# A change to a kernel

A Trainium2 kernel in raw Bass. Each change is traced through the code before it is run; then its result is given, and at the end why.

## The inputs

From the reference program:

~~~python
D_MODEL = 1024
BATCH = 1
SEQ = 128
DEPTH = 2
DEC_BATCH = 1
DEC_SEQ = 512
PAST_LEN = 256
GRID_W = 64
HEAD_DIM = 64
W_A = D_MODEL // 4
W_B = D_MODEL // 2
W_C = D_MODEL - W_A - W_B
H_A = W_A // HEAD_DIM
HD_A = HEAD_DIM
RWKV_DECAY_LORA = 64
RWKV_ICLR_LORA = 64
RWKV_GATE_LORA = 128
DECAY_SCALE = 0.606531
H_B = W_B // HEAD_DIM
DV = HEAD_DIM
DK = HEAD_DIM // 2
ROPE_PAIRS = DK // 4
ROPE_BASE = 10000.0
Q_BLOCK = 128
LRU_BW = HEAD_DIM
LRU_BLOCKS = W_C // LRU_BW
CONV_W = 4
CONV_LEFT = 2
LRU_C = 8.0
PEER_HEADS = 8
PEER_N_KEYS = 128
PEER_TOPK = 16
PEER_DQ = 256
N_EXPERTS = PEER_N_KEYS ** 2
PEER_BLOCK = 128
D_IN = 3 * W_A + 3 * W_B + 2 * W_C
SPLIT_POINTS = (W_A, 2 * W_A, 3 * W_A, 3 * W_A + W_B, 3 * W_A + 2 * W_B, 3 * W_A + 3 * W_B, 3 * W_A + 3 * W_B + W_C)
RMS_EPS = 1e-6
GN_EPS = 64e-5
kernel_name = 'hybrid_diffusion_rwkv7_diffattn_rglru_peer_step'
~~~

The reference program's inputs, by name, type and shape:

~~~text
x_prompt: float32 [1, 128, 1024]
x_sample: float32 [1, 512, 1024]
c: float32 [1, 1024]
cache_k: float32 [1, 2, 8, 256, 64]
cache_v: float32 [1, 2, 8, 256, 64]
state_rwkv: float32 [1, 2, 2, 4, 64, 64]
state_lru: float32 [1, 2, 2, 256]
c_ctx: float32 [1024]
mod_w: float32 [2, 1024, 6144]
mod_b: float32 [2, 6144]
norm1_g: float32 [2, 1024]
norm2_g: float32 [2, 1024]
w_in: float32 [2, 1024, 2816]
w_out: float32 [2, 1024, 1024]
rwkv_w0: float32 [2, 2, 256]
rwkv_wA: float32 [2, 2, 1024, 64]
rwkv_wB: float32 [2, 2, 64, 256]
rwkv_a0: float32 [2, 2, 256]
rwkv_aA: float32 [2, 2, 1024, 64]
rwkv_aB: float32 [2, 2, 64, 256]
rwkv_gA: float32 [2, 1024, 128]
rwkv_gB: float32 [2, 128, 256]
rwkv_kk: float32 [2, 256]
rwkv_ka: float32 [2, 256]
rwkv_rk: float32 [2, 4, 64]
rwkv_ln_g: float32 [2, 256]
diff_lq1: float32 [2, 32]
diff_lk1: float32 [2, 32]
diff_lq2: float32 [2, 32]
diff_lk2: float32 [2, 32]
diff_subln_g: float32 [2, 64]
lru_conv_w: float32 [2, 4, 256]
lru_conv_b: float32 [2, 256]
lru_wa: float32 [2, 2, 4, 64, 64]
lru_ba: float32 [2, 2, 256]
lru_wx: float32 [2, 2, 4, 64, 64]
lru_bx: float32 [2, 2, 256]
lru_lambda: float32 [2, 2, 256]
peer_wq: float32 [2, 1024, 2048]
peer_keys: float32 [2, 8, 2, 128, 128]
peer_u: float32 [2, 16384, 1024]
peer_v: float32 [2, 16384, 1024]
final_norm_g: float32 [1024]
~~~

## The kernel

This version passes the check below. Parts that the changes do not touch are left out, as marked.

~~~python
import itertools
from contextlib import ExitStack
import numpy as np
import concourse.bass as bass
from concourse import mybir
F32 = mybir.dt.float32
# ... lines 7 to 12 stand in the diff
P = 128
D = 1024
DEPTH = 2
NS = 512
NPR = 128
NT = NS + NPR
TILES = NT // P
PAST = 256
GRID_W = 64
KC = D // P
HD = 64
CA = 2
HA = 4
HB = 8
CB = 4
DK = 32
CC = 2
DECAY_SCALE = 0.606531
CH = 64
PH = 8
TOPK = 16
NKEY = 128
# ... lines 35 to 45 left out
for _n, _w in (("ident", P), ("ones", P), ("bones", P), ("iota", P), ("perm", P), ("maskF", P), ("maskB", P),
# ... lines 47 to 58 left out
class Counter:
    def __init__(self, eng, sem):
        self.eng, self.sem, self.n = eng, sem, 0
    def did(self, inst):
        inst.then_inc(self.sem, 1)
        self.n += 1
    def wait(self):
        self.eng.wait_ge(self.sem, self.n)
    def upto(self, n):
        self.eng.wait_ge(self.sem, n)
    def then(self, inst):
        self.did(inst)
        self.wait()
# ... lines 72 to 96 left out
    def sb(self, st, name, shape, dt=F32):
        self.n += 1
        return st.enter_context(self.nc.sbuf_tensor(f"{name}_{self.n}", shape, dt))
class LayerVectors:
# ... lines 101 to 110 left out
    def shifts(self, ve):
# ... lines 112 to 114 left out
        mod_shifts(g, self.c, g.modE[:, bass.ds(self.l * 2 * KC, 2 * KC), :], 0, 2 * KC, (0, "n1", 1))
    def products(self, ve):
        g, c = self.g, self.c
        lq = self.v("lq").rearrange("p (a k) -> p a k", a=4)
        for i in range(2):
            c.then(ve.tensor_tensor(g.tiny[:, 8:8 + DK], lq[:, 2 * i, :], lq[:, 2 * i + 1, :], ALU.mult))
            c.then(ve.tensor_reduce(g.tiny[:, i:i + 1], g.tiny[:, 8:8 + DK], AX.X, ALU.add))
    def exps(self, act):
# ... lines 123 to 126 left out
        nc.scalar.activation(g.nsp2[:, :], self.v("lam"), ACT.Exp, scale=-1.0).then_inc(self.lam_exp, 1)
        act.wait_ge(self.lam_exp, 1)
        nc.scalar.activation(g.nsp[:, :], g.nsp2[:, :], ACT.Ln, bias=1.0).then_inc(self.sp, 1)
    def scalars(self, ve):
        g, c, v = self.g, self.c, self.v
        ve.wait_ge(self.ex, 1)
        c.then(ve.tensor_tensor(g.lam[:, 0:1], g.tiny[:, 2:3], g.tiny[:, 3:4], ALU.subtract))
        c.then(ve.tensor_tensor(g.lam[:, 0:1], g.lam[:, 0:1], v("laminit"), ALU.add))
        c.then(ve.tensor_scalar(g.lam[:, 1:2], g.lam[:, 0:1], -1.0, None, ALU.mult))
        c.then(ve.tensor_scalar(g.lam[:, 2:3], v("laminit"), -1.0, 1.0, ALU.mult, ALU.add))
        c.then(ve.tensor_tensor(g.lam[:, 3:4], g.lam[:, 2:3], v("sub"), ALU.mult))
        c.then(ve.tensor_scalar(g.omka[:, :], v("ka"), -1.0, 1.0, ALU.mult, ALU.add))
        ve.wait_ge(self.sp, 1)
        c.then(ve.tensor_scalar(g.nsp[:, :], g.nsp[:, :], -LRU_C, None, ALU.mult))
# ... lines 141 to 146 left out
def gemm(g, name, weights, n_out, R, SR, rhs, take, source, prefetch=None):
    nc = g.nc
    w_in = [g.sem(f"{name}_w_loaded{i}") for i in range(R)]
    w_hi, w_lo, ready, taken = (g.sem(f"{name}_{x}") for x in ("w_high", "w_low", "sums_ready", "sums_taken"))
    with ExitStack() as st, nc.Block() as block:
        before = source(st)
# ... lines 153 to 165 left out
        def _(act):
            act.sem_inc(ready, SR)
            def high(i, j):
# ... lines 169 to 171 left out
                nc.scalar.activation(hi[:, j % SR, :, :], raw[:, j, :, :], ACT.Copy).then_inc(w_hi, 1)
# ... lines 173 to 182 left out
        def _(pe):
# ... lines 184 to 188 left out
            def column(i, j):
                pe.wait_ge(w_lo, i * R + (j + 1 + R))
                pe.wait_ge(taken, i * R + (j + 1))
# ... lines 192 to 209 left out
        def _(ve):
            ve.sem_inc(taken, R)
            def low(i, j):
# ... lines 213 to 215 left out
                ve.tensor_tensor(lo[:, s, :, :], raw[:, j, :, :], hi[:, s, :, :].bitcast(F32), ALU.subtract).then_inc(w_lo, 1)
            def turn(i, last):
                for j in range(R):
                    ve.wait_ge(ready, i * R + (j + 1 + SR))
                    take(ve, i * R + j, g.ps[:, 2 * j:2 * j + 2, 0:H2]).then_inc(taken, 1)
# ... lines 221 to 235 left out
class Modulation:
    def __init__(self, g, st, weights, out, n, ring, name="mod"):
# ... lines 238 to 242 left out
        self.used, self.row, self.turned, self.taken = (
# ... lines 244 to 261 left out
    def turn(self, pe, i):
        pe.wait_ge(self.row, i + 1)
        if i >= 1:
            pe.wait_ge(self.taken, i)
# ... lines 266 to 269 left out
    def take_row(self, act, i):
# ... lines 271 to 273 left out
        self.g.nc.scalar.activation(self.rows[:, i % 2, :], self.g.ps[:, 5 + i % 2, :], ACT.Copy).then_inc(self.row, 1)
    def take_columns(self, act, i):
        n = MP // P
        act.wait_ge(self.turned, i + 1)
        self.g.nc.scalar.activation(self.out[:, i * n:(i + 1) * n, :], self.g.ps[:, 7, 0:2 * n], ACT.Copy).then_inc(self.taken, 1)
# ... lines 279 to 318 left out
def mod_shifts(g, c, products, first, n, norm):
    v, ve = g.v, c.eng
    c.then(ve.tensor_tensor(g.modT[:, first:first + n, :], products,
                            v("mod_b", first, first + n).unsqueeze(2).broadcast_to([P, n, 2]), ALU.add))
    i, name, part = norm
    c.then(ve.tensor_scalar(g.gain[:, i, :, :], g.modT[:, part * KC:(part + 1) * KC, :], 1.0, None, ALU.add))
    c.then(ve.tensor_tensor(g.gain[:, i, :, :], g.gain[:, i, :, :], v(name).unsqueeze(2).broadcast_to([P, KC, 2]), ALU.mult))
def norm_programs(g, st, name, out, gain, shift, squares, low=None, kept=None, roots=None, chunks=None):
    nc = g.nc
    sq_ready, sum_ready, r_ready, steps = (g.sem(f"{name}_{x}") for x in ("squared", "summed", "root", "steps"))
    log_ready, scaled, normed, lowed = (g.sem(f"{name}_{x}") for x in ("log", "scaled", "normed", "low"))
# ... lines 330 to 335 left out
    def scalar(act):
# ... lines 337 to 339 left out
        nc.scalar.activation(rs[:, 0, :], rs[:, 1, :], ACT.Exp, scale=-0.5).then_inc(r_ready, 1)
        for kc in range(KC):
            act.wait_ge(scaled, kc + 1)
            for c, (a, b) in enumerate(((0, NS), (NS, NT))):
                last = nc.scalar.activation(raw(kc)[:, a:b], raw(kc)[:, a:b], ACT.Identity,
                                            scale=gain(kc, c), bias=shift(kc, c) if shift else 0.0)
            last.then_inc(normed, 1)
            if low is not None:
                act.wait_ge(normed, 2 * kc + 1)
                nc.scalar.activation(out[:, kc, :], raw(kc), ACT.Copy).then_inc(normed, 1)
# ... lines 350 to 355 left out
    def vector(ve):
        c = Counter(ve, steps)
        ve.wait_ge(sum_ready, KC)
        c.did(ve.tensor_scalar(rs[:, 0, :], g.flat[:, 0:NT], 1.0 / D, RMS_EPS, ALU.mult, ALU.add))
        ve.wait_ge(r_ready, 1)
        def lower(kc):
            ve.wait_ge(normed, 2 * kc + 2)
            ve.tensor_tensor(low[:, kc, :], raw(kc), out[:, kc, :].bitcast(F32), ALU.subtract).then_inc(lowed, 1)
        for kc in range(KC):
            if low is not None and kept is None and kc >= 3:
                ve.wait_ge(lowed, kc - 2)
            ve.tensor_tensor(raw(kc), g.xT[:, kc, :], rs[:, 0, :], ALU.mult).then_inc(scaled, 1)
# ... lines 368 to 373 left out
def split_programs(g, name, src, hi, lo):
    nc = g.nc
    high, low = g.sem(f"{name}_high"), g.sem(f"{name}_low")
    def highs(act, chunks):
        for kc in chunks:
            nc.scalar.activation(hi[:, kc, :], src[:, kc, :], ACT.Copy).then_inc(high, 1)
    def lows(ve, chunks):
        for kc in chunks:
            ve.wait_ge(high, kc + 1)
            ve.tensor_tensor(lo[:, kc, :], src[:, kc, :], hi[:, kc, :].bitcast(F32), ALU.subtract).then_inc(low, 1)
    first, rest = range(KC // 2), range(KC // 2, KC)
    return {"scalar_first": lambda act: highs(act, first), "scalar": lambda act: highs(act, rest), "tensor": lambda pe: None,
            "vector_first": lambda ve: lows(ve, first), "vector": lambda ve: lows(ve, rest), "chunk_low": low}
# ... lines 387 to 391 left out
class Recurrence:
# ... lines 393 to 401 left out
        self.last = g.sb(st, "last", [P, 2, CC])
# ... lines 403 to 419 left out
    def convolve(self, ve, k, c):
        w = lambda j: self.g.v("convw", 2 * j + c, 2 * j + c + 1)
        x, o = self.g.proj[:, X0 + c, :], self.xc[c]
        k.then(ve.tensor_scalar(o, x, w(2), self.g.v("convb", c, c + 1), ALU.mult, ALU.add))
        for j in (0, 1, 3):
# ... lines 425 to 431 left out
            k.wait()
# ... lines 433 to 444 left out
    def on_scalar(self, act, column, taken, vectors):
        nc, v = self.g.nc, self.g.v
        sums = self.g.flat[:, 1024 * PROJ_RING:1024 * PROJ_RING + NT]
        if column == 4:
            act.wait_ge(taken, 4)
# ... lines 450 to 459 left out
        for u, first in enumerate(self.GATE_COLUMN):
# ... lines 461 to 468 left out
            if column == first + 1:
# ... lines 470 to 473 left out
                nc.scalar.activation(self.a[u], ga, ACT.Exp, scale=decay).then_inc(self.a_steps, 1)
                nc.scalar.activation(self.h[u], ga, ACT.Tanh, scale=decay).then_inc(self.a_steps, 1)
    def a_steps_of(self, u, root):
        before = [x for x in range(4) if self.GATE_COLUMN[x] + 1 <= self.GATE_COLUMN[u] + (2 if root else 1)]
        roots = [x for x in range(4) if self.GATE_COLUMN[x] + 3 <= self.GATE_COLUMN[u] + (3 if root else 1)]
        return 2 * len(before) + len(roots)
    def on_vector(self, ve, k, column, taken):
        v = self.g.v
        if column in (2, 3):
            ve.wait_ge(taken, column - 1)
            self.convolve(ve, k, column - 2)
        for u, first in enumerate(self.GATE_COLUMN):
# ... lines 486 to 488 left out
            if column == first + 4:
                k.wait()
                ve.wait_ge(self.a_steps, self.a_steps_of(u, True))
                k.then(ve.tensor_tensor(gi, ga, gi, ALU.mult))
# ... lines 493 to 498 left out
                k.wait()
                e = NT - 1 if dr == 0 else NS
                ve.tensor_copy(self.last[:, dr, c:c + 1], h[:, e:e + 1]).then_inc(self.finished, 1)
                if dr:
                    ve.wait_ge(self.gel, c + 1)
                    ve.wait_ge(self.finished, u + 1)
                    k.then(ve.tensor_tensor(h, h, self.h[u - 1], ALU.add))
                    x = self.g.proj[:, G0 + c, :]
                    k.did(ve.tensor_tensor(x, x, h, ALU.mult))
        for u, first in enumerate(self.GATE_COLUMN):
            c, dr = divmod(u, 2)
            ga, gi, a, h = self.ga[u], self.gi[u], self.a[u], self.h[u]
            if column == first + 2:
                ve.wait_ge(self.a_steps, self.a_steps_of(u, False))
                k.then(ve.tensor_tensor(ga, a, a, ALU.mult))
                k.then(ve.scalar_tensor_tensor(h, ga, 1.0, h, ALU.add, ALU.mult))
                ve.tensor_scalar(ga, h, -1.0, None, ALU.mult).then_inc(self.roots_in, 1)
                k.did(ve.tensor_tensor(gi, gi, self.xc[c], ALU.mult))
def proj_stage(g, l):
# ... lines 518 to 520 left out
    w_hi, w_lo, ready, taken, steps = (g.sem(f"proj_{x}") for x in ("w_high", "w_low", "sums_ready", "sums_taken", "lru_steps"))
    vt_ready, vt_taken = g.sem("vtok_ready"), g.sem("vtok_taken")
    loaded, rot, cosd, sind, added = (g.sem(f"rope_{x}") for x in ("consts_loaded", "rotated", "cos_done", "sin_done", "added"))
    with ExitStack() as st, nc.Block() as block:
# ... lines 525 to 551 left out
        def _(pool):
            lru.zero_weights(pool)
            pool.wait_ge(loaded, 32)
            pool.wait_ge(taken, NPROJ)
# ... lines 556 to 573 left out
        def _(act):
            def high(n):
                act.wait_ge(w_in[n % W], 16 * (n // W + 1))
                slot_free(act, n)
                nc.scalar.activation(hi[:, n % W, :, :], raw[:, n % W, :, :], ACT.Copy).then_inc(w_hi, 1)
# ... lines 579 to 584 left out
            for n in range(NPROJ):
                lru.on_scalar(act, n, taken, vectors)
# ... lines 587 to 590 left out
        def _(pe):
# ... lines 592 to 604 left out
            for n in range(R, NPROJ):
                pe.wait_ge(w_lo, n + 1)
                pe.wait_ge(taken, n - R + 1)
# ... lines 608 to 613 left out
            def rotate(c):
                if c == 0:
                    pe.wait_ge(loaded, 32)
                    pe.wait_ge(taken, NPROJ)
# ... lines 618 to 620 left out
            for i in range(NV):
                pe.wait_ge(w_lo, NPROJ + 2 * i + 2)
                at = value_slots(i)[1]
                for t in range(TILES):
                    n = i * TILES + t
                    bank = n % (2 * R)
                    if n < 2 * R:
                        pe.wait_ge(taken, NPROJ - R + bank // 2 + 1)
# ... lines 629 to 638 left out
        def _(ve):
            k = Counter(ve, steps)
            def low(n):
                ve.wait_ge(w_hi, n + 1)
                ve.tensor_tensor(lo[:, n % W, :, :], raw[:, n % W, :, :], hi[:, n % W, :, :].bitcast(F32), ALU.subtract).then_inc(w_lo, 1)
            def rotated(c):
                scale = DK ** -0.5 if Q0 + c < B0 else 1.0
                ve.wait_ge(rot, c + 1)
                ve.scalar_tensor_tensor(tmp[:, 1, c % 2, :], g.ps[:, 2 * R + c % 2, :], scale, cs[:, 1, :], ALU.mult, ALU.mult).then_inc(sind, 1)
                ve.wait_ge(sind, c + 1)
                ve.wait_ge(cosd, c + 1)
                ve.scalar_tensor_tensor(g.proj[:, Q0 + c, 0:NS], tmp[:, 0, c % 2, :], scale, tmp[:, 1, c % 2, :],
# ... lines 651 to 657 left out
            for n in range(NPROJ):
                ve.wait_ge(ready, n + 1)
                if PROJ_ORDER[n] in range(Q0 + 2, X0):
                    k.wait()
                ve.tensor_copy(g.proj[:, PROJ_ORDER[n], :].rearrange("p (h n) -> p h n", n=H2),
                               g.ps[:, 2 * (n % R):2 * (n % R) + 2, 0:H2]).then_inc(taken, 1)
# ... lines 664 to 666 left out
                lru.on_vector(ve, k, n, taken)
            ve.wait_ge(taken, NPROJ)
# ... lines 669 to 684 left out
def rwkv_prepare(g, l, keep, mod):
# ... lines 686 to 691 left out
    with ExitStack() as st, nc.Block() as block:
# ... lines 693 to 742 left out
        def _(act):
            nc.scalar.activation(g.proj[:, LW, :], g.proj[:, LW, :], ACT.Tanh).then_inc(first, 1)
            nc.scalar.activation(g.proj[:, LG, :], g.proj[:, LG, :], ACT.Sigmoid).then_inc(first, 1)
            for c in range(CC):
                nc.scalar.activation(g.outT[:, CA + CB + c, :], g.proj[:, G0 + c, :], ACT.Copy).then_inc(moved, 1)
            act.wait_ge(moved, CC)
            n = 0
            for q, dst, bias in ((0, lw, "w0"), (1, aa, "a0")):
                for i in range(4):
                    act.wait_ge(zs, n + 1)
                    nc.scalar.activation(dst[:, i, :], g.flat[:, 1024 * (n % 2):1024 * (n % 2) + NT], ACT.Sigmoid,
# ... lines 754 to 758 left out
            for c in range(CA):
                act.wait_ge(kk_logs, c + 1)
                nc.scalar.activation(norms[c], squares[c], ACT.Exp, scale=-0.5).then_inc(roots, 1)
            def exponentials(i):
                act.wait_ge(logs, 2 * i + 2)
                nc.scalar.activation(e[:, i % 2, 2, :], e[:, i % 2, 0, :], ACT.Exp, scale=-1.0).then_inc(exps, 1)
# ... lines 765 to 768 left out
            for c in range(CA):
                n = 10 + c
                act.wait_ge(zs, n + 1)
                nc.scalar.activation(gt[:, c, :], g.flat[:, 1024 * (n % 2):1024 * (n % 2) + NT], ACT.Copy).then_inc(z_tk, 1)
# ... lines 773 to 780 left out
        def _(ve):
            k = Counter(ve, kks)
            ve.wait_ge(loaded, 48)
            for c in range(CA):
                k.then(ve.tensor_scalar(kk[:, c, :], g.proj[:, K0 + c, :], v("kk", c, c + 1), None, ALU.mult))
                ve.tensor_tensor(squares[c], kk[:, c, :], kk[:, c, :], ALU.mult).then_inc(sq, 1)
            def log_sums(i):
# ... lines 788 to 795 left out
                ve.tensor_tensor(e[:, i % 2, 1, :], e[:, i % 2, 0, :], lw[:, i, :], ALU.subtract).then_inc(logs, 1)
            def tiled(x):
                return x.rearrange("p (t n) -> p t n", n=P)
            def key_scale(i):
                c, kh = i % CA, g.proj[:, KH0 + i, :]
                k.then(ve.tensor_scalar(kh, aa[:, i, :], v("ka", c, c + 1), g.omka[:, c:c + 1], ALU.mult, ALU.add))
                k.did(ve.tensor_tensor(kh, kh, g.proj[:, K0 + c, :], ALU.mult))
            def key_sums(c):
                n = 8 + c
                ve.wait_ge(zs, n + 1)
                ve.tensor_scalar(norms[c], g.flat[:, 1024 * (n % 2):1024 * (n % 2) + NT], 1e-12, None, ALU.max).then_inc(kk_tk, 1)
# ... lines 807 to 810 left out
            k.then(ve.tensor_scalar(lw[:, :, :], lw[:, :, :], -DECAY_SCALE, None, ALU.mult))
# ... lines 812 to 825 left out
            k.wait()
            bonus(0)
            bonus(1)
            for i in range(4):
# ... lines 830 to 835 left out
                k.wait()
# ... lines 837 to 861 left out
def mix_stage(g, l, keep):
# ... lines 863 to 869 left out
    s_ready, m_ready, e_done, r_ready, scaled = (
# ... lines 871 to 873 left out
    A, B, C, W, S = 0, 1, 2, 3, 4
    OUT = CA * P
    with ExitStack() as st, nc.Block() as block:
# ... lines 877 to 1119 left out
        def _(act):
# ... lines 1121 to 1126 left out
            def scale_second(u):
                act.wait_ge(r_ready, u + 1)
                nc.scalar.activation(flat_probs(u, 1), flat_probs(u, 1), ACT.Copy, scale=sm[:, u % 2, 3:4]).then_inc(scaled, 1)
            def take_turned(u, k):
# ... lines 1131 to 1134 left out
                nc.scalar.activation(pt[:, u % 2, keys], g.ps[:, W, 0:keys.stop - keys.start], ACT.Copy).then_inc(pt_ready, 1)
            def take_keys(n):
                act.wait_ge(bt_ready, n)
                nc.scalar.activation(bt[:, (n - 1) % 2, :, :].rearrange("p i n -> p (i n)"), g.ps[:, (B, C)[n % 2], :], ACT.Copy).then_inc(bt_taken, 1)
            def take(slot, step, name):
                if name.startswith("square"):
                    act.wait_ge(ready, slot + 1)
                    n = int(name[6:])
                    if n == 1:
                        nc.scalar.activation(pw, by_unit(A), ACT.Copy).then_inc(bya, 1)
                        take_keys(2 * step + 2)
                    else:
                        nc.scalar.activation(pwt[:, (n + 1) % 2, :, :], by_unit(C), ACT.Copy).then_inc(bya, 1)
                elif name == "lower":
                    take_keys(2 * step + 1)
                elif name == "inverse":
                    act.wait_ge(tok_ready, step + 1)
                    nc.scalar.activation(tv[:, :, :], g.ps[:, B, :].rearrange("p (i n) -> p i n", i=2), ACT.Copy).then_inc(tok_taken, 1)
# ... lines 1153 to 1168 left out
        def _(ve):
# ... lines 1170 to 1174 left out
            def take(step, name, sums):
# ... lines 1176 to 1206 left out
                else:
# ... lines 1208 to 1213 left out
                    else:
                        o.then(ve.tensor_tensor(szt[:, :, :, :].rearrange("p d c n -> p d (c n)"), sz[:, :, :, :].rearrange("p d c n -> p d (c n)"),
# ... lines 1216 to 1223 left out
                        if i == 1:
                            for dr in range(2):
                                out = g.outT[:, 0:CA, ts[dr] * P:(ts[dr] + 1) * P]
                                o.wait()
# ... lines 1228 to 1234 left out
            def weights(u):
                ve.wait_ge(e_done, 2 * u + 2)
                o.then(ve.reciprocal(sm[:, u % 2, 2:4], sm[:, u % 2, 0:2]))
                ve.tensor_scalar(sm[:, u % 2, 3:4], sm[:, u % 2, 3:4], g.lam[:, 1:2], None, ALU.mult).then_inc(r_ready, 1)
            def combine(u):
                ve.wait_ge(scaled, u + 1)
# ... lines 1241 to 1250 left out
            o.then(ve.memset(g.outT[:, 0:CA, :], 0.0))
# ... lines 1252 to 1276 left out
def mix_finish(g, l, keep):
    nc, v = g.nc, g.v
    ar, gt, pc = keep
    sq, sums, taken, logs, roots, bonus, steps, late = (
        g.sem(f"tail_{x}") for x in ("squared", "summed", "taken", "logs", "roots", "bonus_in", "steps", "mod_late_steps"))
    MEANS, SQUARES, BONUS = 0, CA, CA + CB + CA
    with ExitStack() as st, nc.Block() as block:
# ... lines 1284 to 1286 left out
        flat = lambda n: g.flat[:, 1024 * (n % 2):1024 * (n % 2) + NT]
# ... lines 1288 to 1291 left out
        def _(pe):
            def sum_heads(n, src):
                if n >= 2:
                    pe.wait_ge(taken, n - 1)
# ... lines 1296 to 1309 left out
        def _(act):
            for c in range(CB):
                nc.scalar.activation(s[:, c, :], g.outT[:, CA + c, :], ACT.Square).then_inc(sq, 1)
            for c in range(CA):
                act.wait_ge(taken, MEANS + c + 1)
                nc.scalar.activation(s[:, CB + c, :], g.outT[:, c, :], ACT.Square).then_inc(sq, 1)
            for c in range(CB + CA):
                act.wait_ge(taken, SQUARES + c + 1)
                nc.scalar.activation(s[:, c, :], s[:, c, :], ACT.Ln).then_inc(logs, 1)
            for c in range(CB + CA):
                act.wait_ge(logs, c + 1)
                nc.scalar.activation(s[:, c, :], s[:, c, :], ACT.Exp, scale=-0.5).then_inc(roots, 1)
# ... lines 1322 to 1324 left out
        def _(ve):
            k = Counter(ve, steps)
            for c in range(CA):
                ve.wait_ge(sums, MEANS + c + 1)
                ve.scalar_tensor_tensor(g.outT[:, c, :], flat(MEANS + c), -1.0 / HD, g.outT[:, c, :], ALU.mult, ALU.add).then_inc(taken, 1)
# ... lines 1330 to 1332 left out
            for c in range(CB + CA):
                ve.wait_ge(sums, SQUARES + c + 1)
                ve.tensor_scalar(s[:, c, :], flat(SQUARES + c), 1.0 / HD, SUB_EPS if c < CB else GN_EPS, ALU.mult, ALU.add).then_inc(taken, 1)
            for c in range(CA):
                ve.wait_ge(sums, BONUS + c + 1)
                ve.tensor_tensor(bo[:, c, :], flat(BONUS + c), g.proj[:, V0 + c, :], ALU.mult).then_inc(taken, 1)
# ... lines 1339 to 1342 left out
            ve.wait_ge(taken, BONUS + CA)
# ... lines 1344 to 1346 left out
            k.wait()
            for c in range(CA):
                k.did(ve.tensor_tensor(g.outT[:, c, :], g.outT[:, c, :], bo[:, c, :], ALU.add))
            k.wait()
            for c in range(CA):
                k.did(ve.tensor_tensor(g.outT[:, c, :], g.outT[:, c, :], gt[:, c, :], ALU.mult))
            ve.wait_ge(mod.taken, mod.n)
            mod_shifts(g, Counter(ve, late), g.modL[:, :, :], 2 * KC, 4 * KC, (1, "n2", 4))
def residual_take(g, part):
    def take(ve, oc, sums):
        for a, b in ((0, H2), (H2, NS), (NS, NT)):
            c, h = int(a >= NS), a // H2
            x = g.xT[:, bass.ds(oc, 1), a:b]
            i = ve.scalar_tensor_tensor(x, sums[:, h:h + 1, a - h * H2:b - h * H2], g.modT[:, bass.ds(part * KC + oc, 1), c], x,
# ... lines 1361 to 1366 left out
SPARSE = 2
ND = NT - SPARSE * P
ORDER = [TILES - 1, TILES - 2, *range(TILES - SPARSE)]
class HiddenAhead:
    def __init__(self, g, st, l, x):
        self.g, self.l, self.x = g, l, x
        self.u = g.sb(st, "u", [P, U_RING, KC, P])
        self.hh = g.sb(st, "hh", [P, 2, ND])
# ... lines 1375 to 1381 left out
    def products(self, pe, slot, bank, chunks):
        for kc in chunks:
            mm = pe.matmul(self.g.ps[:, bank, 0:ND], self.u[:, slot, kc, :], self.x[:, kc, 0:ND], start=(kc == 0), stop=(kc == KC - 1))
# ... lines 1385 to 1390 left out
    def gelu(self, act, n, slot):
        act.wait_ge(self.h_ready, n + 1)
        return self.g.nc.scalar.activation(self.hh[:, slot, :], self.g.ps[:, slot, 0:ND], ACT.Gelu)
# ... lines 1394 to 1397 left out
    def spill(self, sync, n, slot):
        sync.wait_ge(self.h_taken, n + 1)
        sync.dma_start(self.g.dram["hidden"][:, bass.ds(n, 1), :], self.hh[:, slot, :].unsqueeze(1)).then_inc(self.spilled[slot], 16)
class Gathered:
# ... lines 1402 to 1407 left out
    def row_numbers(self, ve, k, x, first, second, base):
        k.then(ve.scalar_tensor_tensor(self.act[x][:, :], first, float(NKEY), second, ALU.mult, ALU.add))
        k.then(ve.tensor_scalar(self.rows[x][:, :], self.act[x][:, :], base, None, ALU.add))
    def gather(self, pool, table, x, slot, to):
        rows = bass.IndirectOffsetOnAxis(self.rows[x][:, slot:slot + 1], 0)
# ... lines 1413 to 1444 left out
def select_stage(g, l, h, v16, i16, sel, hid, own):
# ... lines 1446 to 1448 left out
    ready, taken = g.sem("query_sums_ready"), g.sem("query_columns_taken")
# ... lines 1450 to 1464 left out
    with ExitStack() as st, nc.Block() as block:
        norm = norm_programs(g, st, "norm2", h, lambda kc, c: g.gain[:, 1, kc, c:c + 1],
                             lambda kc, c: g.modT[:, 3 * KC + kc, c:c + 1], h, roots=sel[:, 0:2, :])
# ... lines 1468 to 1470 left out
        s = g.sb(st, "s", [P, S_RING, TILES - 1, NKEY])
        s2 = g.sb(st, "s2", [P, 2, TILES - 1, NKEY])
        cand = g.sb(st, "cand", [P, PH, NKEY])
        c2 = g.sb(st, "cand_rest", [P, PH, NKEY])
# ... lines 1475 to 1513 left out
        def _(pe):
# ... lines 1515 to 1517 left out
            def column(i):
                pe.wait_ge(w_in[i % Q_RING], 16 * (i // Q_RING + 1))
                pe.wait_ge(taken, i - 1)
# ... lines 1521 to 1523 left out
            def scores(i):
                if i == 0:
                    pe.wait_ge(keys_loaded, 16)
                pe.wait_ge(taken, i + 1)
# ... lines 1528 to 1540 left out
            def tokens_first(x):
# ... lines 1542 to 1544 left out
                for kc in range(KC):
                    mm = pe.transpose(g.flat[:, at + kc * P:at + (kc + 1) * P], hid.x[:, kc, ORDER[x] * P:(ORDER[x] + 1) * P], g.ident)
# ... lines 1547 to 1568 left out
        def _(act):
            def take(i):
# ... lines 1571 to 1573 left out
                nc.scalar.activation(q[:, i % 2, 0:width(i)], g.ps[:, SUMS + i % 2, 0:width(i)], ACT.Copy).then_inc(taken, 1)
            def scores(i):
# ... lines 1576 to 1578 left out
                nc.scalar.activation(s[:, i % S_RING, 0:len(tiles_of(i)), :], g.ps[:, SCORES, 0:width(i)], ACT.Copy).then_inc(sc_taken, 1)
            norm["scalar_first"](act)
            norm["scalar"](act)
            for what, i in order:
# ... lines 1583 to 1588 left out
                elif what == "tokens":
                    act.wait_ge(turned_h, i + 1)
                    nc.scalar.activation(own.acc[:, i, :], g.flat[:, 512 * TOKENS:512 * TOKENS + D], ACT.Copy).then_inc(tok_ready, 1)
                elif what == "turn":
                    act.wait_ge(tr, i - SPARSE + 1)
                    nc.scalar.activation(sel[:, :, ORDER[i] * P:(ORDER[i] + 1) * P], g.ps[:, TURNED, 0:3 * P], ACT.Copy).then_inc(tr_tk, 1)
# ... lines 1595 to 1598 left out
        def _(ve):
# ... lines 1600 to 1634 left out
            def top16(values, scratch, best, index, dots):
# ... lines 1636 to 1638 left out
                k.wait()
# ... lines 1640 to 1643 left out
                k.wait()
# ... lines 1645 to 1647 left out
                k.wait()
# ... lines 1649 to 1651 left out
                k.wait()
            def select(t, dots):
# ... lines 1654 to 1666 left out
                k.wait()
# ... lines 1668 to 1674 left out
                ve.tensor_tensor(res[:, 2, :, :], top[:, :, :], top[:, :, 0:1].broadcast_to([P, PH, TOPK]), ALU.subtract).then_inc(dif, 1)
                k.wait()
# ... lines 1677 to 1679 left out
                k.wait()
                k.did(ve.tensor_tensor(late[:, 0, :, :], late[:, 1, :, :], hif[:, 1, :, :], ALU.mult))
                k.did(ve.scalar_tensor_tensor(late[:, 2, :, :], hif[:, 1, :, :], -7.0, late[:, 1, :, :], ALU.add, ALU.mult))
                k.wait()
                k.did(ve.tensor_tensor(ranks[:, 0, :, :].rearrange("p k h -> p h k"), hif[:, 0, :, :], late[:, 2, :, :], ALU.add))
                k.did(ve.tensor_tensor(ranks[:, 1, :, :].rearrange("p k h -> p h k"), hif[:, 1, :, :], late[:, 0, :, :], ALU.subtract))
                dots(1)
                k.wait()
# ... lines 1688 to 1693 left out
                k.wait()
# ... lines 1695 to 1698 left out
                k.wait()
                for n in (TOPK // 2, TOPK // 4, TOPK // 8):
# ... lines 1701 to 1703 left out
                    k.wait()
# ... lines 1705 to 1710 left out
                k.wait()
                k.then(ve.reciprocal(sm[:, 1, :], sm[:, 0, :]))
                each = sm[:, 1, :].unsqueeze(2).broadcast_to([P, PH, TOPK])
                if t < SPARSE:
                    flat = [res[:, c, :, :].rearrange("p h k -> p (h k)") for c in range(2)]
                    own.row_numbers(ve, k, t, *flat, g.v("rows"))
                    ve.sem_inc(listed, 1)
                    k.then(ve.tensor_tensor(own.share[t][:, :].rearrange("p (h k) -> p h k", h=PH), res[:, 2, :, :], each, ALU.mult))
                ve.tensor_tensor(res[:, 2, :, :], res[:, 2, :, :], each, ALU.mult).then_inc(out_ready, 1)
            k.did(ve.tensor_copy(iota16[:, :, :, :].rearrange("p m k h -> p m (k h)"),
                                 g.iota[:, 0:TOPK].unsqueeze(2).broadcast_to([P, TOPK, TOPK * PH])))
# ... lines 1722 to 1728 left out
            k.wait()
            select(0, dots_from(0, 0))
            ve.wait_ge(tok_ready, SPARSE)
            dots = dots_from(0, in_columns)
            for i in range(NC, 2 * NC):
                best(i)
                dots(1)
                if i > NC:
                    last(i - 1)
                dots(DOTS_A_COLUMN // 2 - 1)
                second(i)
                dots(DOTS_A_COLUMN // 2)
            last(2 * NC - 1)
            k.wait()
            for t in range(1, TILES):
                select(t, dots_from(in_columns + sum(DOTS_IN_TILE[:t]), DOTS_IN_TILE[t]))
GT_N = 32
TG = ND // GT_N
GB = 4
NG = NKEY // GB
# ... lines 1749 to 1756 stand in the diff
PER_TURN = ROWS * GB // NKEY
LEAD = 13
EARLY = 10
def row_of(m):
    if m < DOTS:
        return divmod(DOTS_AHEAD + m, P)
    m -= DOTS
    if m < LEAD:
        return 0, m
    if m < 2 * P - LEAD:
        half, x = divmod(m - LEAD, 2)
        return x, half + LEAD * (1 - x)
    return 1, m - P
def row_before(m):
    return max([DOTS - 1] + [n for n in range(max(DOTS, m - LEAD - 2), m) if row_of(n)[0] == row_of(m)[0]])
class HeadStart:
    def __init__(self, g, st, l, own):
        self.g, self.l, self.own = g, l, own
        self.v = g.sb(st, "v", [P, 2, D])
        self.ring = g.sb(st, "ring", [P, RING, D])
        self.v_in = [g.sem(f"v_loaded{i}") for i in range(2)]
        self.row_in = [g.sem(f"row_gathered{i}") for i in range(RING)]
        g.gathers += self.row_in
        self.tables = g.dram["peer_u_rows"], g.dram["peer_v"].rearrange("l i (j d) -> (l i j) d", d=D)
    def gather(self, pool, m):
        self.own.gather(pool, self.tables[m >= DOTS], *row_of(m), self.ring[:, m % RING, :]).then_inc(self.row_in[m % RING], 16)
    def load_v(self, sync, i, j):
        sync.dma_start(self.v[:, j % 2, :], self.g.dram["peer_v"][self.l, :, bass.ds((i * GB + j) * D, D)]).then_inc(self.v_in[j % 2], 16)
def gates_stage(g, l, sel, hid, store, head):
    nc, d = g.nc, g.dram
    b_ready, a_ready, mm_ready, taken = (g.sem(f"gate_{x}") for x in ("b_onehots", "a_onehots", "products", "taken"))
# ... lines 1788 to 1799 stand in the diff
            with eng.Fori(0, TG // U_RING - 1) as i:
                for q in range(U_RING):
                    body(i * U_RING + q, q, i, False)
            for q in range(U_RING):
                body(TG - U_RING + q, q, TG // U_RING - 1, True)
        @block.vector
# ... lines 1806 to 1817 stand in the diff
                keys = iota[:, :, :].unsqueeze(1).broadcast_to(dims)
                def col(j, o):
                    duos = s16[:, j, bass.ds(t * GT_N + o * OCT, OCT)].rearrange("p (d n) -> p d n", n=DUO)
                    return duos.unsqueeze(2).broadcast_to(dims)
                for o in range(NO):
                    ve.wait_ge(mm_ready, t * NO + (o + 1))
                    ve.tensor_tensor(ea[:, o % 2, :, :, :], keys, col(0, o), ALU.is_equal).then_inc(a_eq, 1)
                    ve.tensor_tensor(ob[:, o % 2, :, :, :], keys, col(1, o), ALU.is_equal).then_inc(b_ready, 1)
                    ve.wait_ge(a_eq, t * NO + (o + 1))
                    for part in range(PARTS - 1):
                        ve.tensor_tensor(oa[:, o % 2, part, :, :, :], ea[:, o % 2, :, :, :], col(2 + part, o), ALU.mult)
                    n = (OCT - BY_SCALAR) // DUO
                    done = ve.tensor_tensor(oa[:, o % 2, PARTS - 1, 0:n, :, :], ea[:, o % 2, 0:n, :, :], col(1 + PARTS, o)[:, 0:n], ALU.mult)
                    done.then_inc(a_ready, 1)
            turns(ve, tile)
        @block.tensor
        def _(pe):
            def tile(t, q, i, last):
                n, slot = t + (N0 + 1), (q + 1) % U_RING
                for o in range(NO):
# ... lines 1838 to 1840 left out
                    pe.wait_ge(taken, t * NO + (o + 1))
                    for m in range(OCT):
                        at = (4 + m // 4, (m % 4) * P)
                        d, e = divmod(m, DUO)
                        for part in reversed(range(PARTS)):
                            mm = pe.matmul(g.ps[:, at[0], at[1]:at[1] + P], oa[:, o % 2, part, d, :, e], ob[:, o % 2, d, :, e],
                                           start=(part == PARTS - 1), stop=(part == 0))
                    mm.then_inc(mm_ready, 1)
                    if not (last and q == U_RING - 1):
                        if o == 0:
                            pe.wait_ge(hid.u_in[slot], (i + (N0 // U_RING + 1 + (q + 1) // U_RING)) * 16)
                            pe.wait_ge(hid.h_taken, n - 1)
                        half = hid.products(pe, slot, slot % 2, range(o * KC // NO, (o + 1) * KC // NO))
                        if o == NO - 1:
                            half.then_inc(hid.h_ready, 1)
            hid.hidden(pe, N0, N0 // U_RING + 1)
            turns(pe, tile)
        @block.scalar
        def _(act):
            act.sem_inc(taken, 1)
            act.sem_inc(store[0], 16)
            act.sem_inc(store[1], 16)
            def weighted(t, o):
# ... lines 1864 to 1870 stand in the diff
                b, pairs = q % 2, i * (U_RING // 2) + q // 2
                hid.gelu_to_spill(act, t + N0, b, pairs + N0 // 2)
                act.wait_ge(store[b], pairs * 16 + 16)
                for o in range(NO):
                    if o + 1 < NO:
                        weighted(t, o + 1)
                    elif not (last and q == U_RING - 1):
# ... lines 1878 to 1884 stand in the diff
        def _(sync):
            def tile(t, q, i, last):
                if not (last and q >= 2):
                    hid.load(sync, t + (N0 + U_RING), q)
                hid.spill(sync, t + N0, q % 2)
                sync.wait_ge(taken, t * NO + (NO + 1))
                sync.dma_start(d["gates"][:, :, bass.ds(t, 1), :],
                               stage[:, q % 2, :, :].rearrange("p (g b) n -> p g (b n)", b=GB).unsqueeze(2)).then_inc(store[q % 2], 16)
            for j in range(2):
                head.load_v(sync, 0, j)
            turns(sync, tile)
        @block.gpsimd
        def _(pool):
            for m in range(RING):
                head.gather(pool, m)
def experts_stage(g, l, hid, gates_stored, own, sel, head):
    nc, d = g.nc, g.dram
    YN = 2 * (ND // P)
    Y0 = 2
    v_in, v, row_in, ring = head.v_in, head.v, head.row_in, head.ring
# ... lines 1905 to 1911 left out
    with ExitStack() as st, nc.Block() as block:
        gw = sel[:, :, :].rearrange("p a n -> p (a n)")[:, 0:TG * GB * GT_N].rearrange("p (t b n) -> p t b n", t=TG, b=GB)
        x2 = [g.sb(st, f"x{x}", [P, KC, ND], F32R) for x in ("hi", "lo")]
        u2 = [g.sb(st, f"u{x}", [P, 2, KC, P], F32R) for x in ("hi", "lo")]
        v2 = [g.sb(st, f"v{x}", [P, GB, D], F32R) for x in ("hi", "lo")]
        w2 = [g.sb(st, f"w{x}", [P, GB, ND], F32R) for x in ("hi", "lo")]
        ha = hid.u[:, 2, :, :].rearrange("p c n -> p (c n)")[:, 0:2 * ND].rearrange("p (b n) -> p b n", n=ND)
# ... lines 1919 to 1931 left out
        def _(sync):
# ... lines 1933 to 1935 left out
            def load_gates(i):
                sync.dma_start(gw[:, :, :, :].rearrange("p t b n -> p (t b n)"),
                               d["gates"][:, bass.ds(i, 1), :, :].rearrange("p g t m -> p (g t m)")).then_inc(g_in, 16)
            def load_spilled(i, b):
                sync.dma_start(ha[:, b, :], d["hidden"][:, bass.ds(i * 2 + b, 1), :].rearrange("p o n -> p (o n)")).then_inc(s_in[b], 16)
# ... lines 1941 to 1968 left out
        def _(pe):
            def hidden(i, b):
                pe.wait_ge(u_lo, i * 2 + (b + 1))
                pe.wait_ge(hid.h_taken, i * 2 + (AHEAD + b - 1))
                for kc in range(KC):
                    mm = split3(pe, g.ps[:, b, 0:ND], [x[:, b, kc, :] for x in u2], [x[:, kc, :] for x in x2],
# ... lines 1975 to 1995 left out
        def _(act):
            def x_high(half):
                kc = slice(half * KC // 2, (half + 1) * KC // 2)
                nc.scalar.activation(x2[0][:, kc, :], hid.x[:, kc, 0:ND], ACT.Copy).then_inc(x_hi, 1)
            def u_high(i, b, first=False):
# ... lines 2001 to 2003 left out
                nc.scalar.activation(u2[0][:, b, :, :], hid.u[:, b, :, :], ACT.Copy).then_inc(u_hi, 1)
            def v_high(i, j):
                act.wait_ge(v_in[j % 2], i * 32 + 16 * (j // 2 + 1))
                act.wait_ge(added, i * GB + (j + 1))
                nc.scalar.activation(v2[0][:, j, :], v[:, j % 2, :], ACT.Copy).then_inc(v_hi, 1)
            def w_high(i, j):
                act.wait_ge(weighed, i * GB + (j + 1))
                h = (ha if j < 2 else hh)[:, j % 2, :]
                nc.scalar.activation(w2[0][:, j, :], h, ACT.Copy).then_inc(w_hi, 1)
# ... lines 2013 to 2048 left out
        def _(ve):
            def x_low(half):
                kc = slice(half * KC // 2, (half + 1) * KC // 2)
                ve.wait_ge(x_hi, half + 1)
                ve.tensor_tensor(x2[1][:, kc, :], hid.x[:, kc, 0:ND], x2[0][:, kc, :].bitcast(F32), ALU.subtract).then_inc(x_lo, 1)
            def u_low(i, b):
                ve.wait_ge(u_hi, i * 2 + (b + 1))
                ve.tensor_tensor(u2[1][:, b, :, :], hid.u[:, b, :, :], u2[0][:, b, :, :].bitcast(F32), ALU.subtract).then_inc(u_lo, 1)
            def v_low(i, j):
                ve.wait_ge(v_hi, i * GB + (j + 1))
                ve.tensor_tensor(v2[1][:, j, :], v[:, j % 2, :], v2[0][:, j, :].bitcast(F32), ALU.subtract).then_inc(v_lo, 1)
            def weigh(i, j):
# ... lines 2061 to 2065 left out
                h = (ha if j < 2 else hh)[:, j % 2, :].rearrange("p (t n) -> p t n", n=GT_N)
                ve.tensor_tensor(h, gw[:, :, j, :], h, ALU.mult).then_inc(weighed, 1)
            def w_low(i, j):
                ve.wait_ge(w_hi, i * GB + (j + 1))
                h = (ha if j < 2 else hh)[:, j % 2, :]
                ve.tensor_tensor(w2[1][:, j, :], h, w2[0][:, j, :].bitcast(F32), ALU.subtract).then_inc(w_lo, 1)
# ... lines 2072 to 2147 left out
def fold_stage(g, acc):
# ... lines 2149 to 2151 left out
    with ExitStack() as st, nc.Block() as block:
        y = g.sb(st, "y", [P, TILES - SPARSE, D])
        @block.scalar
        def _(act):
            for t in range(TILES - SPARSE):
                nc.scalar.activation(y[:, t, :], g.flat[:, 1024 * (t + 1):1024 * (t + 2)], ACT.Copy).then_inc(moved, 1)
        @block.tensor
        def _(pe):
            for n, t in enumerate(tiles):
# ... lines 2161 to 2164 left out
                for kc in range(KC):
                    at = 1024 * (n % 4) + kc * P
                    src = (y[:, t, :] if t < TILES - SPARSE else acc[:, ORDER.index(t), :])[:, kc * P:(kc + 1) * P]
                    mm = pe.transpose(g.flat[:, at:at + P], src, g.ident)
                mm.then_inc(tr, 1)
        @block.vector
        def _(ve):
            for n, t in enumerate(tiles):
                ve.wait_ge(tr, n + 1)
                c = int(t == TILES - 1)
                for kc in range(KC):
                    at = 1024 * (n % 4) + kc * P
                    x = g.xT[:, kc, t * P:(t + 1) * P]
                    i = ve.scalar_tensor_tensor(x, g.flat[:, at:at + P], g.modT[:, 5 * KC + kc, c:c + 1], x, ALU.mult, ALU.add)
                i.then_inc(tk, 1)
def build(nc, dram):
    ctx = ExitStack()
    with ctx:
        g = Program(nc, ctx, dram)
        g.ps = ctx.enter_context(nc.psum_tensor("ps", [P, 8, 512], F32))
        g.flat = g.ps[:, :, :].rearrange("p b n -> p (b n)")
        g.xT = g.sb(ctx, "xT", [P, KC, NT])
        g.keep = g.sb(ctx, "keep", [P, NKEEP])
        g.ident, g.ones, g.bones, g.iota = (g.keep[:, i * P:(i + 1) * P] for i in range(4))
# ... lines 2189 to 2205 left out
        with nc.Fori(0, DEPTH) as l:
# ... lines 2207 to 2229 left out
            with ExitStack() as s1:
# ... lines 2231 to 2233 left out
                sel = g.sb(s1, "sel", [P, 3, NT])
                with ExitStack() as s3:
                    v16 = g.sb(s3, "v16", [P, TILES, 2 * PH, TOPK])
                    i16 = g.sb(s3, "i16", [P, TILES, 2 * PH, TOPK], U32)
                    select_stage(g, l, h, v16, i16, sel, hid, own)
                gates_stored = [g.sem(f"gate_stored{i}") for i in range(2)]
                head = HeadStart(g, s1, l, own)
                gates_stage(g, l, sel, hid, gates_stored, head)
                experts_stage(g, l, hid, gates_stored, own, sel, head)
# ... lines 2243 to 2260 left out
def constants():
# ... lines 2262 to 2275 left out
    parts = {
        "ident": np.eye(P), "ones": np.ones((P, P)), "bones": same, "iota": np.broadcast_to(i, (P, P)), "perm": perm,
# ... lines 2278 to 2284 left out
def kernel(**inputs):
# ... lines 2286 to 2299 left out
    cols = {
# ... lines 2301 to 2310 left out
        "rows": np.broadcast_to(np.arange(L, dtype=np.float32)[:, None, None] * NKEY * NKEY, (L, P, 1)),
# ... lines 2312 to 2316 left out
    arrays = {
# ... lines 2318 to 2333 left out
        "peer_keys": w["peer_keys"].reshape(L, 2 * PH, NKEY, P).transpose(0, 3, 1, 2),
        "peer_u": w["peer_u"].reshape(L, NKEY, NKEY, KC, P).transpose(0, 2, 4, 3, 1)[:, blocks],
        "peer_v": w["peer_v"].reshape(L, NKEY, NKEY * D),
        "peer_u_rows": w["peer_u"].reshape(L * NKEY * NKEY, D),
# ... lines 2338 to 2347 left out
    dram["gates"] = nc.dram_tensor("gates", (P, NG, TG, GB * GT_N), F32, kind="Internal").ap()
    dram["hidden"] = nc.dram_tensor("hidden", (P, AHEAD, ND), F32, kind="Internal").ap()
# ... lines 2350 to 2359 left out
~~~

## The check

Each version is built for the chip and then run in the instruction-level simulator with its race detector on. The run must end, and the outputs must be finite and agree with the reference within bounds. A version can fail by a data race, a semaphore race, a deadlock, NaN or inf, wrong values, a read of memory that it has not written, or a refusal by the build. The simulator fills memory that was never written with NaN and refuses most reads of bytes that still belong to an earlier tile.

## Change 1, to the kernel above

~~~diff
--- before.py
+++ after.py
@@ -7,6 +7,7 @@
 U32 = mybir.dt.uint32
 F32R = mybir.dt.float32r
 BF16 = mybir.dt.bfloat16
+F16 = mybir.dt.float16
 ALU = mybir.AluOpType
 ACT = mybir.ActivationFunctionType
 AX = mybir.AxisListType
@@ -1749,8 +1750,9 @@
 H2 = NT // 2
 OCT = 16
 DUO = 2
-PARTS = 3
-BY_SCALAR = 8
+PARTS = 2
+BY_SCALAR = 4
+SHARE_SCALE = 2.0 ** 15
 RING = 8
 DOTS = SPARSE * P - DOTS_AHEAD
 ROWS = DOTS + SPARSE * P
@@ -1788,12 +1790,14 @@
     a_eq, a_act, steps = g.sem("gate_a_equal"), g.sem("gate_a_by_scalar"), g.sem("gate_steps")
     N0 = IN_SELECT
     with ExitStack() as st, nc.Block() as block:
-        iota = g.sb(st, "iota_tokens", [P, NKEY, DUO], BF16)
-        s16 = g.sb(st, "sel16", [P, 2 + PARTS, ND], BF16)
-        rest = g.sb(st, "rest", [P, 2, ND])
-        ea = g.sb(st, "ea", [P, 2, OCT // DUO, NKEY, DUO], BF16)
-        oa = g.sb(st, "oa", [P, 2, PARTS, OCT // DUO, NKEY, DUO], BF16)
-        ob = g.sb(st, "ob", [P, 2, OCT // DUO, NKEY, DUO], BF16)
+        iota = g.sb(st, "iota_tokens", [P, NKEY, DUO], F16)
+        s16 = g.sb(st, "sel16", [P, 2 + PARTS, ND], F16)
+        scaled = g.sb(st, "scaled", [P, ND])
+        rest = g.sb(st, "rest", [P, ND])
+        ea = g.sb(st, "ea", [P, 2, OCT // DUO, NKEY, DUO], F16)
+        oa = g.sb(st, "oa", [P, 2, PARTS, OCT // DUO, NKEY, DUO], F16)
+        ob = g.sb(st, "ob", [P, 2, OCT // DUO, NKEY, DUO], F16)
+        above = g.sb(st, "above_first_x_and_u", [P, 2, OCT // DUO, NKEY, DUO], F16)
         stage = g.sb(st, "stage", [P, 2, NKEY, GT_N])
         NO = GT_N // OCT
         def turns(eng, body):
@@ -1806,12 +1810,11 @@
         def _(ve):
             k = Counter(ve, steps)
             k.did(ve.tensor_copy(iota[:, :, :], g.iota.unsqueeze(2).broadcast_to([P, NKEY, DUO])))
-            k.did(ve.tensor_copy(s16[:, 0:3, :], sel[:, :, 0:ND]))
-            k.wait()
-            for i in range(1, PARTS):
-                last = sel[:, 2, 0:ND] if i == 1 else rest[:, 0, :]
-                k.then(ve.tensor_tensor(rest[:, i - 1, :], last, s16[:, 1 + i, :], ALU.subtract))
-                k.then(ve.tensor_copy(s16[:, 2 + i, :], rest[:, i - 1, :]))
+            k.did(ve.tensor_copy(s16[:, 0:2, :], sel[:, 0:2, 0:ND]))
+            k.then(ve.tensor_scalar(scaled[:, :], sel[:, 2, 0:ND], SHARE_SCALE, None, ALU.mult))
+            k.then(ve.tensor_copy(s16[:, 2, :], scaled[:, :]))
+            k.then(ve.tensor_tensor(rest[:, :], scaled[:, :], s16[:, 2, :], ALU.subtract))
+            k.then(ve.tensor_copy(s16[:, 3, :], rest[:, :]))
             ve.sem_inc(mm_ready, 2)
             def tile(t, q, i, last):
                 dims = [P, OCT // DUO, NKEY, DUO]
@@ -1864,7 +1867,7 @@
                 act.wait_ge(a_eq, t * NO + (o + 1))
                 for m in range(OCT - BY_SCALAR, OCT):
                     d, e = divmod(m, DUO)
-                    w = rest[:, PARTS - 2, bass.ds(t * GT_N + (o * OCT + m), 1)]
+                    w = rest[:, bass.ds(t * GT_N + (o * OCT + m), 1)]
                     done = nc.scalar.activation(oa[:, o % 2, PARTS - 1, d, :, e], ea[:, o % 2, d, :, e], ACT.Copy, scale=w)
                 done.then_inc(a_act, 1)
             def tile(t, q, i, last):
@@ -1878,7 +1881,8 @@
                         weighted(t + 1, 0)
                     act.wait_ge(mm_ready, t * NO + (o + 3))
                     nc.scalar.activation(stage[:, b, :, o * OCT:(o + 1) * OCT],
-                                         g.flat[:, OCT * P:2 * OCT * P].rearrange("p (n b) -> p b n", n=OCT), ACT.Copy).then_inc(taken, 1)
+                                         g.flat[:, OCT * P:2 * OCT * P].rearrange("p (n b) -> p b n", n=OCT), ACT.Copy,
+                                         scale=1.0 / SHARE_SCALE).then_inc(taken, 1)
             weighted(0, 0)
             turns(act, tile)
         @block.sync
~~~

### Trace

**Step 1. The hunks in order.**
- Header: adds the dtype name `F16`.
- Constants: `PARTS` 3→2, `BY_SCALAR` 8→4, new `SHARE_SCALE = 2.0 ** 15`.
- Allocation: `iota`, `s16`, `ea`, `oa`, `ob` become F16. `s16` has 4 rows, `rest` is 2-D, `scaled` and `above` are new. `stage` moves.
- Vector prologue: six counted instructions on `steps`. They write `iota`, `s16`, `scaled`, `rest`.
- Scalar `weighted`: `w` is taken from the 2-D `rest`.
- Scalar evacuation of `g.flat[:, OCT*P:2*OCT*P]` (banks 4 to 7): gains `scale=1.0 / SHARE_SCALE`.

**Step 2. Shapes and space.**
ND = 640 − 256 = 384. OCT//DUO = 8, NO = 32/16 = 2.

Before: iota 512, s16 5·384·2 = 3840, rest 3072, ea 2·8·128·2·2 = 8192, oa 24576, ob 8192. `stage` began at 48384 and ended at 81152, relative to the block's base.

After: iota 512, s16 3072, scaled 1536, rest 1536, ea 8192, oa 16384, ob 8192, above 8192. `stage` begins at 47616 and ends at 80384.

The total falls by 768 bytes, so space is no concern.

**Step 3. Does moving `stage` expose the store DMA to the next block's writes?**
`gates_stored` is handed to `experts_stage`, so the last stores may still be reading `stage` when that block begins. Its allocations start from the same base, if the contexts are released as a stack:
- `x2`: two of 8·384·4 = 12288, so 0 to 24576.
- `u2`: two of 8192, to 40960.
- `v2`: two of 16384, to 73728.
- `w2`: two of 6144, to 86016.

`stage` at 47616 stays above 40960, so `x2` and `u2` remain clear. Without `above` it would start at 39424 and cut into the low half of `u2`.

For `v2` high, slot 0 is 40960–45056 and slot 1 is 45056–49152. The old start 48384 and the new start 47616 both fall in slot 1.

In `v2` low, slot 1 is 61440–65536. It contains the boundary of the two stage slots both before (64768) and now (64000).

In `w2` low, slot 0 is 79872–81408. It contains the end of `stage` both before (81152) and now (80384).

Every slot therefore overlaps the same stage slots as before. Where the experts block waits on the stores is left out, but the same waits need to cover the same slots. The spacer itself carries no DMA, since it is never referenced.

**Step 4. The prologue's order on the Vector engine.**
The Trainium skill's VectorE page says that program order alone does not make a same-engine read after write safe, so each dependency needs a wait.
- `k.did` iota: count 1.
- `k.did` `s16[:, 0:2, :]`: 2.
- `k.then` `scaled`: 3, waits for 3.
- `k.then` `s16[:, 2, :]` from `scaled`: 4, waits.
- `k.then` `rest` = scaled − s16[2]: 5, waits.
- `k.then` `s16[:, 3, :]` from `rest`: 6, waits.

Every reader stands behind the wait for its writer. The old code also made 2 + 2·2 = 6 increments, so the total on `steps` is unchanged for whatever resets it between layers.

`sel[:, 0:2, 0:ND]` and `sel[:, 2, 0:ND]` lie in columns 0 to 383, the dense tiles. `select_stage` fills those through its "turn" copies. The moved read touches the same columns as before.

**Step 5. Are all parts of `oa` written and indexed rightly?**
Vector: `range(PARTS - 1)` gives part 0 only, with `col(2, o)` = s16[2], the high half. Part 1 uses `col(1 + PARTS, o)` = s16[3], the low half. n = (16 − 4)/2 = 6, so d = 0..5.

Scalar: m = 12..15, giving d = 6, 7 with e = 0, 1. It writes part `PARTS - 1` = 1. Together d = 0..7 is complete, with no overlap.

PE: `reversed(range(2))` gives part 1 with start true and part 0 with stop true. That is one two-matmul group per token, and no third part is read. The groups of one bank run one after another in disjoint columns, so clearing written bits does not disturb finished sums.

**Step 6. Is `rest` ready when ScalarE reads it?**
`weighted(0, 0)` waits `a_eq` ≥ 1. That increment is on an `is_equal` issued after the Vector engine's wait for count 6, so `rest` (count 5) has landed. The index t·32 + o·16 + m reaches at most 11·32 + 16 + 15 = 383, inside 384. A `[P, 1]` fp32 scale is legal for ACTIVATE.

**Step 7. Slot reuse with fewer instructions.**
`mm_ready` starts at 2. For global octet 0 the Vector waits for 1, for octet 1 for 2, for octet 2 for 3, which is the matmuls of octet 0. A middle octet, t = 5 and o = 1, waits for 12, meaning octet 9 is done, and octet 11 uses the same slot as 9. The last, t = 11 and o = 1, waits for 24: octet 21 done.

ScalarE writes `oa` only after `a_eq` of the same octet, so its write inherits that order. Whether PE waits for both `a_ready` and `a_act` lies in left-out lines 1838 to 1840. Both semaphores still rise by one per octet, since `done` ends each loop. The removed part-1 multiply carried no increment.

**Step 8. Range and precision of the F16 values.**
Could scaling by 32768 overflow fp16's 65504? The weights are built from differences to the top score and multiplied by the reciprocal of their sum. The exponent itself is left out, but the form is a softmax with shares at most 1, so `scaled` is at most about 32768. No inf arises.

Keys 0 to 127 are exact in fp16, so `is_equal` stays exact. The residue is at most 8 near the top, and its fp16 rounding leaves about 22 bits. For small shares the scale puts fp16's least normal, 2^-14, at 2^-29 of the share. Even flushed low parts would cost only about that absolutely. ScalarE rounds `rest` times 0 or 1 into fp16, the same value as s16[3].

**Step 9. Is the scale undone exactly once?**
PSUM holds 32768 times the gate in fp32. The copy to `stage` multiplies by 2^-15, which is exact. ACTIVATE computes `func(scale * in + bias)`, so Copy with an immediate is legal, and `taken` is still incremented once. The sparse path uses `own.share`, written from `res` in the selection stage, so it never sees the scale.

**Step 10. Legality.**
16-bit SBUF tensors feed `tensor_tensor`. Both matmul operands are F16, and the PSUM output is fp32. The fp32-minus-F16 subtraction writes fp32, and the Vector ALU computes in fp32. All inputs start at partition 0. The Trainium skill does not list fp16 for the matmul by name, though it excludes nothing here. No old index such as `rest[:, i, ...]` survives in the printed lines.

**Step 11. Weighing.**
No fault was found on any schedule. The riskiest access is the moved `stage`, read by stores that may outlive the block. `above` keeps it at 47616, above 40960, where `x2` and `u2` end. Residual doubt lies in the left-out waits and in the slightly reduced precision. The forecast is a pass.

Verdict before the run: it passes the check (chance of passing: 90 in 100).

### Result

The version passed the check. It also gave the right result on a Trainium2 chip.

## Why change 1 passed

A near version failed with a data race:

~~~text
RaceCondition: Single-core race (core 0)
WRITE(ulo_115) without proper synchronization with prior op READ(stage_111) that updates gate_stored0 to 112, but this WRITE only waited on gate_stored0 >= 96 since its last clear or decrement (8 increments before that are not counted). The prior op is SDMA packets on HWDGE queue of SP (qSPDynamicHW) engines 0,1,2,3,4,5,6,7,8,9,10,11,12,13,14,15 (#265 on engine 0).
[cut]
~~~

From that version to this one:

~~~diff
--- before.py
+++ after.py
@@ -1798,4 +1798,5 @@
         oa = g.sb(st, "oa", [P, 2, PARTS, OCT // DUO, NKEY, DUO], F16)
         ob = g.sb(st, "ob", [P, 2, OCT // DUO, NKEY, DUO], F16)
+        above = g.sb(st, "above_first_x_and_u", [P, 2, OCT // DUO, NKEY, DUO], F16)
         stage = g.sb(st, "stage", [P, 2, NKEY, GT_N])
         NO = GT_N // OCT
~~~

The easiest break is address reuse between blocks. A store issued from SP may still be reading `stage` when `experts_stage` fills buffers at the same base.

The fp16 change shrinks what precedes `stage` from 48384 to 39424 bytes. In `experts_stage`, `x2` takes 0 to 24576 and `u2` 24576 to 40960, its low half from 32768. A `stage` at 39424 therefore overlaps the last 1536 bytes of that half.

The near version's message names that pair: WRITE(ulo_115) against READ(stage_111). `store[0]` starts at 16 and gains 16 for each of six stores, so the last brings it to 112. The write waited only for 96, the value the scalar engine's last `act.wait_ge(store[b], pairs * 16 + 16)` reaches with `pairs` 5. The last store of slot 0 was unordered with it.

The line `above = g.sb(...)` adds 8192 bytes, so `stage` begins at 47616, past `u2`. In the earlier passing kernel the larger `oa` and `s16` kept it at 48384; the new `scaled` takes up what `rest` gave up.

The rule, from the message: a wait for that DMA's full count orders an engine's overwrite of a buffer that the DMA reads; a wait for an earlier count of that semaphore does not. `v2` and `w2` still overlap `stage`; no wait on the stores stands in the printed lines of `experts_stage`, and the simulator passed these writes.

The trace in hindsight. The forecast was right. Step 3 decided it: without `above`, `stage` "would start at 39424 and cut into the low half of `u2`", which is the pair the message names. The result settles, for the simulator, the order of `v2` and `w2` against the stores, the waits before the matmuls in step 7, and the fp16 accuracy of step 8. It also ran right on a chip. Steps 3 and 7 rested on left-out waits, step 3 also on a guess that the blocks' allocations share a base, which the message supports; step 8 rested on a softmax form whose exponent is left out.

To carry over. When buffers shrink ahead of one that a DMA still reads at the end of a block, recompute its new byte range and check that each later buffer now overlapping it is written after a wait for the last DMA's full count.
